# A change to a kernel

A Trainium2 kernel in Tile. Each change is traced through the code before it is run; then its result is given, and at the end why.

## The inputs

From the reference program:

~~~python
D_MODEL = 1024
BATCH = 1
SEQ = 512
DEPTH = 2
LRU_WIDTH = D_MODEL // 2
LRU_BLOCKS = 8
LRU_BLOCK = LRU_WIDTH // LRU_BLOCKS
CONV_WIDTH = 4
LRU_C = 8.0
RET_HEADS = 8
RET_DIM = 64
RET_WIDTH = RET_HEADS * RET_DIM
RET_CHUNK = 128
RET_THETA = 10000.0
AB_IN = 2 * LRU_WIDTH + 4 * RET_WIDTH
AB_OUT = LRU_WIDTH + RET_WIDTH
NSA_HEADS = 16
NSA_KV_GROUPS = 4
NSA_HEAD_DIM = 64
NSA_REP = NSA_HEADS // NSA_KV_GROUPS
KV_WIDTH = NSA_KV_GROUPS * NSA_HEAD_DIM
CMP_LEN = 32
CMP_STRIDE = 16
SLC_LEN = 64
SLC_TOPK = 16
WINDOW = 512
NSA_QBLOCK = 32
ROPE_THETA = 500000.0
ROT_DIM = NSA_HEAD_DIM // 4
NSA_IN = NSA_HEADS * NSA_HEAD_DIM + 6 * KV_WIDTH + 3 * NSA_HEADS
FFN_HIDDEN = ((8 * D_MODEL // 3 + 255) // 256) * 256
EPS = 1e-6
NEG = -1e30
BIG = 1e30
N_EVEN = (DEPTH + 1) // 2
N_ODD = DEPTH // 2
kernel_name = 'hybrid_rglru_retention_nsa'
~~~

The reference program's inputs, by name, type and shape:

~~~text
x: float32 [1, 512, 1024]
attn_norm: float32 [2, 1024]
ab_w_in: float32 [1, 1024, 3072]
conv_w: float32 [1, 4, 512]
conv_b: float32 [1, 512]
gate_a_w: float32 [1, 8, 64, 64]
gate_a_b: float32 [1, 512]
gate_x_w: float32 [1, 8, 64, 64]
gate_x_b: float32 [1, 512]
lru_lambda: float32 [1, 512]
ab_w_out: float32 [1, 1024, 1024]
nsa_w_in: float32 [1, 1024, 2608]
cmp_pe_k: float32 [1, 32, 64]
cmp_k_w1: float32 [1, 2048, 64]
cmp_k_w2: float32 [1, 64, 64]
cmp_pe_v: float32 [1, 32, 64]
cmp_v_w1: float32 [1, 2048, 64]
cmp_v_w2: float32 [1, 64, 64]
nsa_w_out: float32 [1, 1024, 1024]
ffn_norm: float32 [2, 1024]
ffn_w1: float32 [2, 1024, 2816]
ffn_w3: float32 [2, 1024, 2816]
ffn_w2: float32 [2, 2816, 1024]
final_norm: float32 [1024]
~~~

## The kernel

This version passes the check below. Parts that the changes do not touch are left out, as marked.

~~~python
# ... lines 1 to 4 stand in the diff
from concourse import mybir
F32 = mybir.dt.float32
F32R = mybir.dt.float32r
AF = mybir.ActivationFunctionType
ALU = mybir.AluOpType
AX = mybir.AxisListType
PSUM = bass.MemoryType.PSUM
P = 128
D = 1024
S = 512
NT = S // P
KD = D // P
LW = 512
RH = 8
RD = 64
H = 16
G = 4
R = 4
DH = 64
FH = 2816
NH = FH // P
CL = 32
CS = 16
NC = (S - CL) // CS + 1
# ... lines 29 to 35 stand in the diff
        e = ctx.enter_context
        self.const = e(tc.tile_pool(name="const", bufs=1))
# ... lines 38 to 52 stand in the diff
        return self.gr.tile(shape, dt, tag="g2", name=name)
    def s1(self, shape, name, dt=F32):
        return self.sm.tile(shape, dt, tag="sm", name=name)
    def psA(self, name):
        return self.pa.tile([P, 512], F32, tag="a", name=name)
    def psB(self, name):
        return self.pb.tile([P, 512], F32, tag="b", name=name)
    def psC(self, name):
        return self.pc.tile([P, 512], F32, tag="c", name=name)
# ... lines 62 to 99 stand in the diff
        return hi, lo
    def put_hg(self, hg, k, h, gcol):
        nc = self.nc
# ... lines 103 to 108 stand in the diff
        nc = self.nc
        if k == 0:
            nc.scalar.activation(self.acc[:, c], h, AF.Square)
            return
        sq = self.g2([P, S], name="sq")[:, c]
# ... lines 114 to 117 left out
    def stat_r(self, tiles=range(NT), last=None):
        nc = self.nc
        n = len(tiles)
        ps = self.psC("ps_stat")
        for j, part in enumerate([self.acc] if last is None else [self.acc, last]):
            for i, t in enumerate(tiles):
                nc.tensor.matmul(ps[:, i:i + 1], part[:, t * P:(t + 1) * P] if j == 0 else part[:, i * P:(i + 1) * P], self.ones[:, 0:1], start=(j == i == 0),
                                 stop=(i == n - 1 and (j == 1 or last is None)))
        ms = self.s1([P, NT], "ms")[:, 0:n]
        nc.vector.tensor_scalar(ms, ps[:, 0:n], 1.0 / D, EPS, op0=ALU.mult, op1=ALU.add)
        r = self.const.tile([P, NT], F32, tag="rtok", name="rtok", bufs=2)[:, 0:n]
        nc.gpsimd.tensor_tensor(r, ms, self.mhalf[:, 0:n], op=ALU.pow)
        return r
    def stat_bc(self, r):
        n = r.shape[1]
        pb = self.psC("ps_rbc")
# ... lines 134 to 136 left out
    def stat_rb(self, r):
        rb = self.const.tile([P, S], F32, tag="rbc", name="rbc", bufs=1)
        self.nc.scalar.copy(rb, self.stat_bc(r))
        return rb
# ... lines 141 to 144 left out
        self.ones = c.tile([P, 8], F32, name="ones")
# ... lines 146 to 155 left out
        self.gain = [v[:, 8 * i:8 * i + 8] for i in range(5)]
# ... lines 157 to 160 left out
        self.ident = c.tile([P, P], F32, name="ident")
# ... lines 162 to 168 left out
        def take(n):
            nonlocal o
            t = self.tab[:, o:o + n]
            o += n
            return t
# ... lines 174 to 187 left out
    def softplus(self):
        nc = self.nc
        V = nc.vector
# ... lines 191 to 193 left out
        V.tensor_tensor(az, z, self.lam, op=ALU.max)
# ... lines 195 to 197 left out
        V.tensor_scalar(den, ex, 2.0, None, op0=ALU.add)
        V.reciprocal(den, den)
        V.tensor_tensor(s, ex, den, op=ALU.mult)
        V.tensor_tensor(s2, s, s, op=ALU.mult)
        terms = 9
# ... lines 203 to 206 left out
        V.tensor_tensor(acc, acc, s, op=ALU.mult)
        V.tensor_scalar(rel, z, 0.0, None, op0=ALU.max)
        V.scalar_tensor_tensor(acc, acc, 2.0, rel, op0=ALU.mult, op1=ALU.add)
        p4, m8 = t("p4"), t("m8")
        V.tensor_scalar(p4, acc, 4.0, None, op0=ALU.mult)
        V.tensor_scalar(m8, acc, -8.0, None, op0=ALU.mult)
        return p4, m8
# ... lines 214 to 220 stand in the diff
        self.setup()
        hg = self.new_hg()
# ... lines 223 to 246 stand in the diff
                T.matmul(px[m], wl[:, c], HH(k), start=False, stop=False)
                T.matmul(px[m], wh[:, c], HL(k), start=False, stop=(k == KD - 1))
            if k == KD - 2:
                r = self.stat_r()
        rb = self.stat_rb(r)
# ... lines 252 to 256 left out
        for m in range(4):
# ... lines 258 to 263 left out
            for ax, dst, bias in ((0, tt, self.gab), (1, iv, self.gxb)):
                pg = self.psC("ps_gate")
                T.matmul(pg, self.gw[m // 2][:, m % 2, ax, :], c, start=True, stop=True)
                last = A.activation(dst[:, m, :], pg, AF.Sigmoid, bias=bias[:, m:m + 1])
        rdec = {}
        for nm, dec in (("q", self.qdec), ("k", self.kdec)):
            t = self.const.tile([P, NT, RH], F32, name="rdec_" + nm)
# ... lines 271 to 292 stand in the diff
                    b = self.g2([P, S], name="b_qk")
                    bv, ev, dv = (x.rearrange("p (h z d) -> p h z d", z=2, d=32) for x in (b, e, dst[:, t, :]))
                    sn = self.rsin[:, t:t + 1, :].broadcast_to([P, RH, 32])
                    for z in range(2):
                        V.tensor_tensor(bv[:, :, z, :], ev[:, :, 1 - z, :], sn, op=ALU.mult)
                    for z, op in ((0, ALU.subtract), (1, ALU.add)):
                        V.tensor_tensor(dv[:, :, z, :], dv[:, :, z, :], bv[:, :, z, :], op=op)
                yield t
        def lru():
            es = []
            for m in range(4):
# ... lines 304 to 312 left out
                V.tensor_scalar(t, t, -1.0, 1.0, op0=ALU.mult, op1=ALU.add)
                yield
            for m in range(4):
                e, t, u = es[m], tt[:, m, :], iv[:, m, :]
                self.after(A.activation(e, e, AF.Sqrt, scale=-1.0), tanh)
                Q.tensor_tensor(u, u, e, op=ALU.mult)
# ... lines 319 to 339 stand in the diff
            Q.tensor_tensor(y, y, xc[:, m, :], op=ALU.mult)
            A.copy(lruH[:, m, :], y)
            V.tensor_tensor(lruL[:, m, :], y, lruH[:, m, :].bitcast(F32), op=ALU.subtract)
        for _ in project("g"):
            pass
        h = self.h = [self.b8([P, 4, S], name="h") for _ in range(2)]
        for k in range(KD):
            nc.sync.dma_start(h[k // 4][:, k % 4, :], a["xT"][k])
        ret = self.retention_out(oT, tok["g"])
# ... lines 349 to 365 stand in the diff
    def retention_core(self, tok):
        nc = self.nc
        V, A, Q, T = nc.vector, nc.scalar, nc.gpsimd, nc.tensor
        zs = None
        for t in range(NT):
            qt, kt, vt = (tok[n][:, t, :] for n in "qkv")
            tr = {}
            for n, src in (("q", qt), ("k", kt)):
                pt = self.psC("ps_tr")
# ... lines 375 to 379 left out
            for par in range(2):
# ... lines 381 to 384 left out
                sx = self.g2([P, 4, P], name="sT")
# ... lines 386 to 419 left out
    def retention_out(self, o, g):
        nc = self.nc
        V, A, Q, T = nc.vector, nc.scalar, nc.gpsimd, nc.tensor
        retH = self.b8([P, 4, S], F32R, name="retH")
        retL = self.b8([P, 4, S], F32R, name="retL")
        for t in range(NT):
            Q.tensor_tensor(g[:, t, :], g[:, t, :], o[:, t, :], op=ALU.mult)
            pt = self.psC("ps_tr")
            for p in range(4):
                T.transpose(pt[:, p * P:(p + 1) * P], g[:, t, p * P:(p + 1) * P], self.ident)
            p4 = pt.rearrange("p (a b) -> p a b", a=4)
            oh, ol = retH[:, :, t * P:(t + 1) * P], retL[:, :, t * P:(t + 1) * P]
            A.copy(oh, p4)
            V.tensor_tensor(ol, p4, oh.bitcast(F32), op=ALU.subtract)
        return retH, retL
    def after(self, inst, dep):
        self.tc.add_manual_dep(
# ... lines 437 to 505 stand in the diff
            for _ in late:
                pass
            late = self.final(c, last)
        for _ in late:
            pass
        return hn
    def rope(self, x, n, cos, sin):
        V, Q = self.nc.vector, self.nc.gpsimd
# ... lines 514 to 518 left out
        V.tensor_tensor(c, v, cs, op=ALU.mult)
        V.tensor_tensor(s, v, sn, op=ALU.mult)
# ... lines 521 to 523 left out
        self.nc.scalar.activation(dst, src.unsqueeze(2).broadcast_to(list(dst.shape)), AF.Copy, scale=scale)
    def load_gates(self):
        nc = self.nc
        raw = self.g2([P, KD, 48], name="wg_raw")
# ... lines 528 to 533 left out
    def layer1(self, hg):
        nc, a, tc = self.nc, self.a, self.tc
        V, A, Q, T = nc.vector, nc.scalar, nc.gpsimd, nc.tensor
# ... lines 537 to 539 left out
        A.copy(self.triNeg, self.tneg)
        hdram = self.dram.tile([KD, P, S], F32, name="hdram")
        for k in range(KD):
            nc.sync.dma_start(hdram[k], self.h[k // 4][:, k % 4, :])
        cw = self.b8([P, 2, 16, DH], name="cw1")
# ... lines 545 to 562 stand in the diff
            T.matmul(ps[0:96, :], wg(k), HH(k), start=(k == 0), stop=(k == KD - 1))
            if k < KD - 1:
                T.matmul(ps[0:48, :], wg(k)[:, 0:48], HL(k), start=False, stop=False)
            if k == KD - 2:
# ... lines 567 to 580 stand in the diff
            T.transpose(pt[:, t * 96:(t + 1) * 96], gf[0:96, t * P:(t + 1) * P], self.ident[0:96, 0:96])
        gate = self.const.tile([P, NT, 48], F32, name="gate")
        p4 = pt[:, 0:NT * 96].rearrange("p (t z c) -> p t z c", t=NT, z=2)
        A.copy(gate, p4[:, :, 0])
        V.tensor_tensor(gate, p4[:, :, 1], gate, op=ALU.add)
        for t in range(NT):
            A.activation(gate[:, t, :], gate[:, t, :], AF.Sigmoid, scale=r[:, t:t + 1])
        r8 = self.const.tile([P, NT], F32, name="r8")
        V.tensor_scalar(r8, r, DH ** -0.5, None, op0=ALU.mult)
        T2 = [self.b8([P, G, S], name="t2") for _ in range(2)]
# ... lines 591 to 602 stand in the diff
                self.twice(kv, ps[:, x * G * DH:(x + 1) * G * DH].rearrange("p (g d) -> p g d", g=G), r[:, t:t + 1])
                kvs.append(kv.rearrange("p g z d -> p (g z d)"))
            def turn(t=t, kvs=kvs):
                for x in range(2):
                    pt = self.psC("ps_tr")
                    for g in range(G):
                        T.transpose(pt[:, g * P:(g + 1) * P], kvs[x][:, g * P:(g + 1) * P], self.ident)
                    p4 = pt.rearrange("p (g c) -> p g c", g=G)
# ... lines 611 to 617 stand in the diff
                ps = self.psC("ps_c")
                n = G * NC
                for m in range(16):
                    T.matmul(ps[0:DH, 0:n], cw[:, x, m, :], T2[x][:, :, 2 * m:2 * m + CS * (NC - 1) + 1:CS], start=(m == 0), stop=(m == 15))
                cb = cbias[x]
                hid = self.g2([P, G, 32], name="hid")
                V.memset(hid[0:DH], 0.0)
                A.activation(hid[0:DH, :, 0:NC], ps[0:DH, 0:n].rearrange("p (g n) -> p g n", g=G), AF.Gelu_apprx_tanh, bias=cb[0:DH])
                p2 = self.psC("ps_c2")
                T.matmul(p2[:, 0:DH], hid[0:DH], c2[0:DH, x, 0:DH], start=True, stop=True)
                if x:
                    vc = self.const.tile([P, P], F32R, name="vc")
                    A.copy(vc[:, 0:DH], p2[:, 0:DH])
                    V.tensor_tensor(vc[:, DH:P], p2[:, 0:DH], vc[:, 0:DH].bitcast(F32), op=ALU.subtract)
                    continue
                kc = self.g2([P, 2, DH], name="kc")
                self.twice(kc.unsqueeze(1), p2[:, 0:DH].unsqueeze(1), 1.0)
                self.rope(kc, 2, self.ccos, self.csin)
                pt = self.psC("ps_tr")
                T.transpose(pt[:, 0:P], kc.rearrange("p z d -> p (z d)"), self.ident)
                kc2 = self.const.tile([P, G, 2, 32], F32R, name="kc2")
                p3 = pt[:, 0:P].rearrange("p (g n) -> p g n", g=G)
                A.copy(kc2[:, :, 0], p3)
# ... lines 641 to 653 stand in the diff
                kf = ks.rearrange("p g z d -> p (g z d)")
                vp = ps[:, G * DH:].rearrange("p (g d) -> p g d", g=G)
                vh, vl = vv[:, t, :, 0:DH], vv[:, t, :, DH:P]
                A.activation(vh, vp, AF.Copy, scale=r[:, t:t + 1])
                V.scalar_tensor_tensor(vl, vp, r[:, t:t + 1], vh.bitcast(F32), op0=ALU.mult, op1=ALU.subtract)
                def turn(b=b, t=t, kf=kf):
                    pt = self.psC("ps_tr")
                    for g in range(G):
                        T.transpose(pt[:, g * P:(g + 1) * P], kf[:, g * P:(g + 1) * P], self.ident)
                    p4 = pt.rearrange("p (g c) -> p g c", g=G)
                    for gp in range(2):
# ... lines 665 to 671 stand in the diff
        qlate = self.b8([P, 2, H, DH], name="qlate")
        stacked = set()
        def stack(t, qf, c):
            pt = self.psC("ps_tr")
            for p in range(4):
                T.transpose(pt[:, p * P:(p + 1) * P], qf[:, p * P:(p + 1) * P], self.ident)
            p4 = pt.rearrange("p (g c) -> p g c", g=4)
            for par in range(2):
                hi, lo = (slice(0, DH), slice(DH, P))[::1 - 2 * par]
                hs = QS[t][:, 8 * c + par:8 * c + 8:2, :]
# ... lines 682 to 708 stand in the diff
            self.plan("w1o", u, 2048)
        self.plan_ffn(1)
# ... lines 711 to 726 stand in the diff
    def attention(self, QS, stack, stacked, qlate, halves, KH, KL, VV, kc2, vc, gate, OH, OL, fill):
        nc = self.nc
        V, A, Q, T = nc.vector, nc.scalar, nc.gpsimd, nc.tensor
        cmp_pt = {}
        out_ps = {}
        def compressed(i):
# ... lines 733 to 738 left out
            for half in range(2):
                ps = self.psA("ps_s")
                ph = ps.rearrange("p (r g z n) -> p r g z n", r=R, g=2, z=2)
# ... lines 742 to 804 left out
            u.nm = self.sm.tile([P, 2], F32, tag="nm", name="nm")
# ... lines 806 to 857 left out
        tiles = halves[0] + halves[1]
        units = [make(i, g, bs) for i in tiles for g in range(G) for bs in (((0,), (1,)) if i >= 2 else ((0, 1),))]
# ... lines 860 to 914 left out
        while pend:
            block_v(*pend.pop(0))
        while side:
            advance()
        for i, g in list(out_ps):
# ... lines 920 to 928 stand in the diff
        t0 = c.start // P
        r = self.stat_r(range(t0, t0 + n), last)
        yield
        pb = self.stat_bc(r)
        yield
# ... lines 934 to 939 left out
    def run(self):
        hg = self.layer0()
# ... lines 942 to 946 left out
        hg = self.ffn(0, hg, self.gain[2])
# ... lines 948 to 950 left out
        hg = self.layer1(hg)
        if self.upto == 2:
            return
        self.ffn(1, hg, None, want_hg=False)
# ... lines 955 to 976 left out
    return np.ascontiguousarray(np.concatenate(cols, axis=1).astype(f))
def pack(i):
# ... lines 979 to 997 left out
    fm = lambda w, mk: c(w.reshape(w.shape[0] // P, P, -1, mk, P).transpose(2, 1, 3, 0, 4).reshape(w.shape[1] // P // mk, P, -1))
    tm = lambda w: c(w.reshape(2, 4, P, -1, 512).transpose(3, 0, 2, 1, 4).reshape(-1, P, 2048))
    sec = lambda n: w[:, n * 512:(n + 1) * 512]
    o["w0t"] = tm(np.concatenate([sec(n) for n in (1, 2, 3, 4, 0, 5)], axis=1))
    wo = i["ab_w_out"][0]
# ... lines 1003 to 1011 stand in the diff
    o["w1o"] = fm(i["nsa_w_out"][0], 2)
    o["cw1"] = c(np.stack([i["cmp_%s_w1" % n][0].reshape(16, P, DH).transpose(1, 0, 2) for n in "kv"], axis=1))
    c2 = np.zeros((P, 2, DH + 16), f)
    for x, n in enumerate("kv"):
        c2[:DH, x, :DH] = i["cmp_%s_w2" % n][0]
# ... lines 1017 to 1031 left out
~~~

## The check

Each version is built for the chip and then run in the instruction-level simulator with its race detector on. The run must end, and the outputs must be finite and agree with the reference within bounds. A version can fail by a data race, a semaphore race, a deadlock, NaN or inf, wrong values, a read of memory that it has not written, or a refusal by the build. The simulator fills memory that was never written with NaN and refuses most reads of bytes that still belong to an earlier tile. Tile gives a tile its slot at its first write; tiles of one tag take their slots in the order in which the code first writes them, while other ready work may be reordered; a deadlock over slots is found when the kernel is built.

## Change 1, to the kernel above

~~~diff
--- before.py
+++ after.py
@@ -1,4 +1,5 @@
 from contextlib import ExitStack
+from functools import partial
 import numpy as np
 import concourse.bass as bass
 import concourse.tile as tile
@@ -29,7 +30,18 @@
 ROT = 16
 EPS = 1e-6
 NEG = -1e30
-QUADS = ((0, 4), (4, 4), (8, 3))
+NSET = 6
+BUFS_W = 4
+class Weights:
+    def __init__(self, trunk, part):
+        self.trunk, self.part, self.parts = trunk, part, []
+    def at(self, a, b):
+        n = self.part
+        i = a // n
+        assert (b - 1) // n == i
+        while len(self.parts) <= i:
+            self.parts.append(self.trunk.next_part())
+        return tuple(x[:, a - n * i:b - n * i] for x in self.parts[i])
 class Trunk:
     def __init__(self, ctx, tc, a, out, dbg=None, upto=99):
         self.tc, self.nc, self.a, self.out, self.dbg, self.upto = tc, tc.nc, a, out, dbg or {}, upto
@@ -38,15 +50,16 @@
         self.big = e(tc.tile_pool(name="big", bufs=13))
         self.gr = e(tc.tile_pool(name="gr", bufs=12))
         self.sm = e(tc.tile_pool(name="sm", bufs=12))
-        self.wr = e(tc.tile_pool(name="wr", bufs=2))
-        self.wh = e(tc.tile_pool(name="wh", bufs=3))
-        self.wl = e(tc.tile_pool(name="wl", bufs=3))
+        self.wr = e(tc.tile_pool(name="wr", bufs=BUFS_W))
+        self.wh = e(tc.tile_pool(name="wh", bufs=BUFS_W))
+        self.wl = e(tc.tile_pool(name="wl", bufs=BUFS_W))
         self.pa = e(tc.tile_pool(name="pa", bufs=4, space=PSUM))
         self.pb = e(tc.tile_pool(name="pb", bufs=2, space=PSUM))
         self.pc = e(tc.tile_pool(name="pc", bufs=2, space=PSUM))
         self.dram = e(tc.tile_pool(name="dram", bufs=1, space=bass.MemoryType.DRAM))
-        self.units = []
-        self.ready = []
+        self.sources, self.loaded, self.streams, self.ready = [], [], [], []
+        self.n_loaded = self.n_freed = 0
+        self.ahead = 3
     def b8(self, shape, dt=F32, name="b8"):
         return self.big.tile(shape, dt, tag="b8", name=name)
     def g2(self, shape, dt=F32, name="g2"):
@@ -62,38 +75,107 @@
     def tap(self, name, ap):
         if name in self.dbg:
             self.nc.sync.dma_start(self.dbg[name], ap)
-    def plan(self, name, idx, n):
-        self.units.append((self.a[name][idx], n))
-    def blank(self):
-        src, n = self.units.pop(0)
-        w = self.wr.tile([P, 2048], F32, tag="wr", name="wr")
-        hi = self.wh.tile([P, 2048], F32R, tag="wh", name="whi")
-        lo = self.wl.tile([P, 2048], F32R, tag="wl", name="wlo")
-        return w[:, 0:n], src, hi, lo
-    def split(self, w, hi, lo, c):
-        self.nc.scalar.copy(hi[:, c], w[:, c])
-        self.nc.vector.tensor_tensor(lo[:, c], w[:, c], hi[:, c].bitcast(F32), op=ALU.subtract)
-    def fetch(self):
-        with self.tc.high_priority(offset=10):
-            w, src, hi, lo = self.blank()
+    def raw(self):
+        return self.wr.tile([P, 2048], F32, tag="wr", name="wr")
+    def pair(self):
+        return tuple(p.tile([P, 1024], F32R, tag=t, name=n) for p, t, n in ((self.wh, "wh", "whi"), (self.wl, "wl", "wlo")))
+    def load(self):
+        while self.sources and self.n_loaded < self.n_freed + BUFS_W:
+            src, n = self.sources.pop(0)
+            w = self.raw()[:, 0:n]
             self.nc.sync.dma_start(w, src)
-            n, k = w.shape[1], 4
-            for i in range(k):
-                self.split(w, hi, lo, slice(i * n // k, (i + 1) * n // k))
-        self.ready.append((hi, lo))
+            self.loaded.append(w)
+            self.n_loaded += 1
+    def freed(self):
+        self.n_freed += 1
+        self.load()
+    def take(self):
+        self.load()
+        return self.loaded.pop(0)
+    def split(self, x):
+        n = x.shape[1]
+        hi, lo = (t[:, 0:n] for t in self.pair())
+        k = 2 if n > 512 else 1
+        for i in range(k):
+            c = slice(i * n // k, (i + 1) * n // k)
+            self.nc.scalar.copy(hi[:, c], x[:, c])
+        self.nc.vector.tensor_tensor(lo, x, hi.bitcast(F32), op=ALU.subtract)
+        return hi, lo
+    def plan(self, name, idx, n, part=1024):
+        self.sources.append((self.a[name][idx], n))
+        def parts():
+            w = self.take()
+            for c in range(0, n, part):
+                yield self.split(w[:, c:c + part])
+            self.freed()
+        self.streams.append(parts())
+    def plan_set(self, name, idx, n):
+        for j in range(4):
+            self.sources.append((self.a[name][idx + (j,)], n))
+        Q = self.nc.gpsimd
+        def parts():
+            b11, b21 = self.take(), self.take()
+            h = [slice(c, min(c + 1024, n)) for c in range(0, n, 1024)]
+            sub = lambda o, x, y: Q.tensor_tensor(o, x, y, op=ALU.subtract)
+            b12 = None
+            for c in h:
+                yield self.split(b11[:, c])
+                b12 = self.take() if b12 is None else b12
+                sub(b11[:, c], b12[:, c], b11[:, c])
+            b22 = self.take()
+            for c in h:
+                yield self.split(b21[:, c])
+            for c in h:
+                sub(b12[:, c], b22[:, c], b12[:, c])
+            for c in h:
+                yield self.split(b11[:, c])
+                sub(b11[:, c], b22[:, c], b11[:, c])
+            for c in h:
+                yield self.split(b11[:, c])
+                sub(b21[:, c], b21[:, c], b11[:, c])
+            self.freed()
+            for x in (b22, b12, b21):
+                for c in h:
+                    yield self.split(x[:, c])
+                self.freed()
+        self.streams.append(parts())
     def prefetch(self, n):
-        while self.units and len(self.ready) < n:
-            self.fetch()
-    def unit(self, ahead=2):
-        self.prefetch(1 + ahead)
+        while self.streams and len(self.ready) < n:
+            with self.tc.high_priority(offset=10):
+                x = next(self.streams[0], None)
+            if x is None:
+                self.streams.pop(0)
+            else:
+                self.ready.append(x)
+    def next_part(self):
+        self.prefetch(1 + self.ahead)
         return self.ready.pop(0)
-    def mm3(self, ps, terms, first=True, last=True):
-        mm = self.nc.tensor.matmul
+    def unit(self, part=1024):
+        return Weights(self, part)
+    def mm3(self, ps, terms, first=True, last=True, onto=False):
+        mm = partial(self.nc.tensor.matmul, skip_group_check=onto)
         n = len(terms)
         for k, (ah, al, bh, bl) in enumerate(terms):
             mm(ps, ah, bh, start=(first and k == 0), stop=False)
             mm(ps, ah, bl, start=False, stop=False)
             mm(ps, al, bh, start=False, stop=(last and k == n - 1))
+    def stream_t(self, HH, HL, name="ps_t"):
+        w = [self.unit(), self.unit()]
+        ps = [self.psA(name) for _ in range(4)]
+        for i in range(4):
+            for t in range(4):
+                c = slice(t * P, (t + 1) * P)
+                terms = []
+                for k in (2 * i, 2 * i + 1):
+                    wk = w[k // 4].at(k % 4 * S, (k % 4 + 1) * S)
+                    if name == "ps_y":
+                        terms.append((wk[0][:, c], wk[1][:, c], HH(k), HL(k)))
+                    else:
+                        terms.append((HH(k)[:, c], HL(k)[:, c], wk[0], wk[1]))
+                self.mm3(ps[t], terms, i == 0, i == 3)
+                if i == 3:
+                    yield t, ps[t]
+                yield 4 * i + t, None
     def new_hg(self):
         hi = [self.b8([P, 4, S], F32R, name="hgh") for _ in range(2)]
         lo = [self.b8([P, 4, S], F32R, name="hgl") for _ in range(2)]
@@ -103,6 +185,75 @@
         hi, lo = hg[0][k // 4][:, k % 4, :], hg[1][k // 4][:, k % 4, :]
         nc.scalar.activation(hi, h, AF.Copy, scale=gcol)
         nc.vector.scalar_tensor_tensor(lo, h, gcol, hi.bitcast(F32), op0=ALU.mult, op1=ALU.subtract)
+    def new_sg(self):
+        t = lambda *n: self.b8([P, *n], F32R, name="sg")
+        return t(2, 4, 256), [t(4, 2, 256) for _ in range(2)], [[t(2, 4, 256) for _ in range(2)] for _ in range(2)]
+    def sg_at(self, sg, n, p, c):
+        i = int(n[-1])
+        if n == "A11":
+            return tuple(sg[0][:, z, p, c] for z in range(2))
+        if n[0] == "A":
+            return tuple(sg[1][z][:, p, 0 if n == "A12" else 1, c] for z in range(2))
+        return tuple(sg[2][z][p // 2][:, p % 2, i - 1, c] for z in range(2))
+    def put_sg(self, sg, k, h, gain):
+        V, A = self.nc.vector, self.nc.scalar
+        x = self.g2([P, 2, 256], name="xg")
+        A.activation(x.rearrange("p t s -> p (t s)"), h, AF.Copy, scale=gain[:, k:k + 1])
+        p = k // 2
+        def put(hi, lo, v):
+            A.copy(hi, v)
+            V.tensor_tensor(lo, v, hi.bitcast(F32), op=ALU.subtract)
+        if k % 2 == 0:
+            self.even = x
+            put(*(sg[0][:, z, p, :] for z in range(2)), x[:, 0])
+            return
+        x, y = self.even, x
+        put(*(sg[1][z][:, p] for z in range(2)), y)
+        u, v = (self.g2([P, 2, 256], name="sx") for _ in range(2))
+        V.tensor_tensor(u[:, 0], x[:, 1], y[:, 1], op=ALU.add)
+        V.tensor_tensor(u[:, 1], u[:, 0], x[:, 0], op=ALU.subtract)
+        V.tensor_tensor(v[:, 0], x[:, 0], x[:, 1], op=ALU.subtract)
+        V.tensor_tensor(v[:, 1], y[:, 0], u[:, 1], op=ALU.subtract)
+        for i, w in ((0, u), (2, v)):
+            put(*(sg[2][z][p // 2][:, p % 2, i:i + 2] for z in range(2)), w)
+    def strassen(self, sg, n, after, last):
+        nc = self.nc
+        V, A = nc.vector, nc.scalar
+        w = self.unit()
+        ps = {}
+        rest = {}
+        def keep(b, name, i, r):
+            c = rest[name, i] = self.g2([P, S], name="part")[:, 0:n]
+            A.activation(c, ps[b, i][:, 0:n], AF.Copy, scale=r())
+        def add(b, name, i, r):
+            c = rest.pop((name, i))
+            V.scalar_tensor_tensor(c, ps[b, i][:, 0:n], r(), c, op0=ALU.mult, op1=ALU.add)
+            after(name, i, c)
+        R = lambda t: (lambda: self.rtok[:, t:t + 1])
+        for j, (b, op) in enumerate((("X", "A11"), ("Y", "A12"), ("V", "S1"), ("X", "S2"), ("V", "S4"), ("X", "S3"), ("Z", "A22"))):
+            last(j)
+            if j == 1:
+                for i in range(2):
+                    keep("X", "11", i, R(i))
+            first = j in (0, 1, 2, 6)
+            for i in range(2):
+                if first:
+                    ps[b, i] = self.psA("ps_" + b) if b in "XV" else self.psB("ps_" + b)
+                o = ps[b, i][:, 0:n]
+                self.mm3(o, [self.sg_at(sg, op, p, slice(i * P, (i + 1) * P)) + w.at((j * 4 + p) * n, (j * 4 + p + 1) * n) for p in range(4)], first, True, j in (3, 4, 5))
+                if j == 1:
+                    add("Y", "11", i, R(i))
+                elif j == 2:
+                    keep("V", "22", i, R(2 + i))
+                elif j == 3:
+                    keep("X", "12", i, R(i))
+                elif j == 4:
+                    add("V", "12", i, R(i))
+                elif j == 5:
+                    keep("X", "21", i, R(2 + i))
+                    add("X", "22", i, R(2 + i))
+                elif j == 6:
+                    add("Z", "21", i, R(2 + i))
     def stat_start(self):
         self.acc = self.const.tile([P, S], F32, tag="acc", name="acc", bufs=1)
     def stat_add(self, k, h, c=slice(0, S), last_apart=False):
@@ -214,7 +365,7 @@
     def layer0(self):
         nc, a = self.nc, self.a
         V, A, Q, T = nc.vector, nc.scalar, nc.gpsimd, nc.tensor
-        for u in range(12):
+        for u in range(2, 12):
             self.plan("w0t", u, 2048)
         for u in range(4):
             self.plan("w0o", u, 2048)
@@ -223,24 +374,26 @@
         HH = lambda k: hg[0][k // 4][:, k % 4, :]
         HL = lambda k: hg[1][k // 4][:, k % 4, :]
         xin = [self.b8([P, 4, S], name="xin") for _ in range(2)]
-        wx = [self.blank() for _ in range(2)]
+        raws = [self.raw() for _ in range(2)]
+        wx = [self.pair() for _ in range(4)]
         self.stat_start()
         for k in range(KD):
             x = xin[k // 4][:, k % 4, :]
-            w, src, hi, lo = wx[k // 4]
             c = slice((k % 4) * S, (k % 4 + 1) * S)
-            nc.sync.dma_start(w[:, c], src[:, c])
+            w = raws[k // 4][:, c]
+            hi, lo = (t[:, (k % 2) * S:(k % 2 + 1) * S] for t in wx[k // 2])
+            nc.sync.dma_start(w, a["w0t"][k // 4][:, c])
             nc.sync.dma_start(x, a["xT"][k])
-            nc.scalar.copy(hi[:, c], w[:, c])
+            nc.scalar.copy(hi, w)
             self.put_hg(hg, k, x, self.gain[0][:, k:k + 1])
-            nc.vector.tensor_tensor(lo[:, c], w[:, c], hi[:, c].bitcast(F32), op=ALU.subtract)
+            nc.vector.tensor_tensor(lo, w, hi.bitcast(F32), op=ALU.subtract)
         for k in range(KD):
             self.stat_add(k, xin[k // 4][:, k % 4, :])
-        wx = [tuple(v.rearrange("p (k c) -> p k c", k=4) for v in u[2:]) for u in wx]
+        self.n_loaded, self.n_freed = 2, 2
         self.setup2()
         px = [self.psA("ps_x") for _ in range(3)] + [self.psB("ps_x")]
         for k in range(KD):
-            wh, wl = (w[:, k % 4, :] for w in wx[k // 4])
+            wh, wl = (w[:, (k % 2) * S:(k % 2 + 1) * S] for w in wx[k // 2])
             for m in range(4):
                 c = slice(m * P, (m + 1) * P)
                 T.matmul(px[m], wh[:, c], HH(k), start=(k == 0), stop=False)
@@ -271,22 +424,21 @@
             V.tensor_tensor(t, dec, r.unsqueeze(2).broadcast_to([P, NT, RH]), op=ALU.mult)
             rdec[nm] = t
         tok = {}
-        def units():
-            return [tuple(x.rearrange("p (k c) -> p k c", k=4) for x in self.unit()) for _ in range(2)]
         def project(nm):
             dst = tok[nm] = self.b8([P, NT, S], name="tok_" + nm)
-            w = units()
-            for t in range(NT):
-                ps = self.psA("ps_t")
-                tc_ = slice(t * P, (t + 1) * P)
-                self.mm3(ps, [(HH(k)[:, tc_], HL(k)[:, tc_], w[k // 4][0][:, k % 4, :], w[k // 4][1][:, k % 4, :]) for k in range(KD)])
+            turns = []
+            for t, ps in self.stream_t(HH, HL):
+                if ps is None:
+                    yield t
+                    continue
                 if nm == "v":
                     A.activation(dst[:, t, :], ps, AF.Copy, scale=r[:, t:t + 1])
                 elif nm == "g":
                     A.activation(dst[:, t, :], ps, AF.Silu, scale=r[:, t:t + 1])
                 else:
                     e = self.g2([P, S], name="e_qk")
-                    V.tensor_tensor(e.rearrange("p (h d) -> p h d", h=RH), ps.rearrange("p (h d) -> p h d", h=RH), rdec[nm][:, t, :].unsqueeze(2).broadcast_to([P, RH, RD]), op=ALU.mult)
+                    with self.tc.high_priority(offset=60):
+                        V.tensor_tensor(e.rearrange("p (h d) -> p h d", h=RH), ps.rearrange("p (h d) -> p h d", h=RH), rdec[nm][:, t, :].unsqueeze(2).broadcast_to([P, RH, RD]), op=ALU.mult)
                     e4 = e.rearrange("p (x d) -> p x d", d=32)
                     d4 = dst[:, t, :].rearrange("p (x d) -> p x d", d=32)
                     Q.tensor_tensor(d4, e4, self.rcos[:, t:t + 1, :].broadcast_to([P, 2 * RH, 32]), op=ALU.mult)
@@ -319,21 +471,18 @@
                 V.tensor_tensor_scan(xc[:, m, :], t, u, 0.0, op0=ALU.mult, op1=ALU.add)
                 yield
         steps = lru()
-        plan = [0, 2, 2, 2, 2]
         for nm in "qkv":
             for t in project(nm):
-                for _ in range(plan.pop(0) if plan else 0):
+                if t % 2:
                     next(steps, 0)
         for _ in steps:
             pass
         oT = self.retention_core(tok)
         lruH = self.b8([P, 4, S], F32R, name="lruH")
         lruL = self.b8([P, 4, S], F32R, name="lruL")
-        w = units()
-        for m in range(4):
-            c = slice(m * P, (m + 1) * P)
-            ps = self.psA("ps_y")
-            self.mm3(ps, [(w[k // 4][0][:, k % 4, c], w[k // 4][1][:, k % 4, c], HH(k), HL(k)) for k in range(KD)])
+        for m, ps in self.stream_t(HH, HL, "ps_y"):
+            if ps is None:
+                continue
             y = self.g2([P, S], name="y")
             V.tensor_tensor(y, ps, rb, op=ALU.mult)
             A.activation(y, y, AF.Gelu_apprx_tanh)
@@ -349,17 +498,17 @@
         hg = None
         for half, (oh, ol) in enumerate(((lruH, lruL), ret)):
             if half:
-                hg = self.new_hg()
+                hg = self.new_sg()
                 self.stat_start()
             for m in range(8):
                 if m % 4 == 0:
-                    wh, wl = (w.rearrange("p (m k c) -> p m k c", m=4, k=4) for w in self.unit())
+                    w = self.unit()
                 ps = self.psA("ps_f")
-                self.mm3(ps, [(wh[:, m % 4, k, :], wl[:, m % 4, k, :], oh[:, k, :], ol[:, k, :]) for k in range(4)])
+                self.mm3(ps, [w.at((m % 4 * 4 + k) * P, (m % 4 * 4 + k + 1) * P) + (oh[:, k, :], ol[:, k, :]) for k in range(4)])
                 hm = h[m // 4][:, m % 4, :]
                 V.tensor_tensor(hm, ps, hm, op=ALU.add)
                 if half:
-                    self.put_hg(hg, m, hm, self.gain[1][:, m:m + 1])
+                    self.put_sg(hg, m, hm, self.gain[1])
                     self.stat_add(m, hm)
         self.tap("h0", h[0])
         return hg
@@ -437,69 +586,109 @@
             getattr(inst, "ins", inst), getattr(dep, "ins", dep).name,
             mybir.DependencyInfo(mybir.DependencyClass.NoSync, mybir.DependencyReason.DATA), reason="table order")
     def plan_ffn(self, layer):
-        for half in range(2):
-            for j in range(11):
-                self.plan("wff%d" % layer, half * 11 + j, 2048)
-            for m in range(8):
-                self.plan("w2_%d" % layer, half * 8 + m, 11 * P)
-    def ffn(self, layer, hg, gain_next, want_hg=True):
+        for ph in range(3):
+            for j in range(2):
+                if 2 * ph + j < 5:
+                    self.plan_set("wff%d" % layer, (2 * ph + j,), 2048)
+                else:
+                    self.plan_set("wfg%d" % layer, (), 1024)
+            for j in range(2):
+                if ph < 2 or j == 0:
+                    self.plan("w2a%d" % layer, 2 * ph + j, 2048)
+                else:
+                    self.plan("w2b%d" % layer, 0, 1024)
+            for j in range(2):
+                if ph < 2:
+                    self.plan("w2c%d" % layer, 2 * ph + j, 2048)
+                else:
+                    self.plan("w2d%d" % layer, j, 1536, 768)
+    def ffn(self, layer, sg, gain_next, want_hg=True):
         nc = self.nc
         V, A, Q, T = nc.vector, nc.scalar, nc.gpsimd, nc.tensor
-        HH = lambda k: hg[0][k // 4][:, k % 4, :]
-        HL = lambda k: hg[1][k // 4][:, k % 4, :]
         h = self.h
-        r = rb = None
+        self.rtok = None
         hn = None
-        for half in range(2):
-            gh = [None] * 11
-            gl = [None] * 11
-            for q0, n in QUADS:
-                ghq = self.b8([P, 4, S], F32R, name="gh")
-                glq = self.b8([P, 4, S], F32R, name="gl")
-                for j in range(q0, q0 + n):
-                    wh, wl = (w.rearrange("p (u k c) -> p u k c", u=2, k=KD) for w in self.unit())
-                    pu, pv = self.psA("ps_u"), self.psA("ps_v")
-                    for ps, u in ((pu, 0), (pv, 1)):
-                        self.mm3(ps, [(wh[:, u, k, :], wl[:, u, k, :], HH(k), HL(k)) for k in range(KD)])
-                        if r is None:
-                            r = self.stat_r()
-                    if rb is None:
-                        rb = self.stat_rb(r)
-                    s = self.g2([P, S], name="s")
-                    V.tensor_tensor(s, pu, rb, op=ALU.mult)
-                    A.activation(s, s, AF.Silu)
-                    v = self.g2([P, S], name="v")
-                    V.tensor_tensor(v, pv, rb, op=ALU.mult)
-                    Q.tensor_tensor(v, v, s, op=ALU.mult)
-                    gh[j], gl[j] = ghq[:, j - q0, :], glq[:, j - q0, :]
-                    A.copy(gh[j], v)
-                    V.tensor_tensor(gl[j], v, gh[j].bitcast(F32), op=ALU.subtract)
-            if half and want_hg:
+        later = []
+        def flush(j):
+            while later and later[0][0] <= j:
+                later.pop(0)[1]()
+        for ph in range(3):
+            gs = []
+            for q in range(2):
+                n = S if 2 * ph + q < 5 else S // 2
+                nj = n // P
+                g = [self.b8([P, 4, S], F32R, name="g" + x) for x in "hl"]
+                gs.append((g, nj))
+                vals = {}
+                def turn(t, v, g=g, nj=nj):
+                    pt = self.psC("ps_tr")
+                    for j in range(nj):
+                        T.transpose(pt[:, j * P:(j + 1) * P], v[:, j * P:(j + 1) * P], self.ident)
+                    p4 = pt[:, 0:nj * P].rearrange("p (j c) -> p j c", j=nj)
+                    hi, lo = (x[:, 0:nj, t * P:(t + 1) * P] for x in g)
+                    A.copy(hi, p4)
+                    V.tensor_tensor(lo, p4, hi.bitcast(F32), op=ALU.subtract)
+                def after(name, i, c):
+                    if name[1] == "2":
+                        A.activation(c, c, AF.Silu)
+                    t = 2 * (name[0] == "2") + i
+                    if t not in vals:
+                        vals[t] = c
+                        return
+                    u = vals.pop(t)
+                    Q.tensor_tensor(c, c, u, op=ALU.mult)
+                    later.append((6 if t < 2 else 8, partial(turn, t, c)))
+                def before(j):
+                    if j == 1 and self.rtok is None:
+                        self.rtok = self.stat_r()
+                    flush(j)
+                flush(7)
+                later[:] = [(j - 7, f) for j, f in later]
+                self.strassen(sg, n, after, before)
+            if ph == 2 and want_hg:
                 self.load_gates()
                 hn = self.new_hg()
-            if half:
+            if ph == 2:
                 self.stat_start()
             tail = []
-            for m in range(8):
-                wh, wl = (w[:, 0:11 * P].rearrange("p (j c) -> p j c", j=11) for w in self.unit())
+            def part(ps, q, first, last, w, c=slice(0, S)):
+                (gh, gl), n = gs[q]
+                self.mm3(ps, [w(j) + (gh[:, j, c], gl[:, j, c]) for j in range(n)], first, last)
+            def done(m, ps):
                 hm = h[m // 4][:, m % 4, :]
-                if half and not want_hg and m >= 6:
-                    tail.append((m, wh, wl, hm))
-                    continue
-                ps = self.psB("ps_2")
-                self.mm3(ps, [(wh[:, j, :], wl[:, j, :], gh[j], gl[j]) for j in range(11)])
                 V.tensor_tensor(hm, ps, hm, op=ALU.add)
-                if half:
+                if ph == 2:
                     if want_hg:
                         self.put_hg(hn, m, hm, gain_next[:, m:m + 1])
                     self.stat_add(m, hm)
+            flush(7)
+            w = [self.unit(), self.unit()]
+            ps = [self.psA("ps_2") for _ in range(4)]
+            nj = [gs[q][1] for q in range(2)]
+            at = lambda w, i: w.at(i * P, i * P + P)
+            for m in range(4):
+                part(ps[m], 0, True, False, lambda j: at(w[0], m * nj[0] + j))
+                if m == 2:
+                    flush(99)
+            for m in range(4):
+                part(ps[m], 1, False, True, lambda j: at(w[1], m * nj[1] + j))
+                done(m, ps[m])
+            w = self.unit(sum(nj) * P)
+            for m in range(4, 8):
+                if ph == 2 and not want_hg and m >= 6:
+                    tail.append((m, h[m // 4][:, m % 4, :]))
+                    continue
+                p2 = self.psA("ps_2")
+                for q in range(2):
+                    part(p2, q, q == 0, q == 1, lambda j: at(w, (m - 4) * sum(nj) + q * nj[0] + j))
+                done(m, p2)
         late = iter(())
         for c in (slice(0, S // 2), slice(S // 2, S)) if tail else ():
-            for m, wh, wl, hm in tail:
+            for m, hm in tail:
                 ps = self.psB("ps_2")[:, c]
-                for j in range(11):
-                    self.mm3(ps, [(wh[:, j, :], wl[:, j, :], gh[j][:, c], gl[j][:, c])], j == 0, j == 10)
-                    if (m, j) in ((6, 4), (6, 9), (7, 0)):
+                for q in range(2):
+                    part(ps, q, q == 0, q == 1, lambda j: at(w, (m - 4) * sum(nj) + q * nj[0] + j), c)
+                    if q == 0 or m == 6:
                         next(late, 0)
                 V.tensor_tensor(hm[:, c], ps, hm[:, c], op=ALU.add)
                 last = self.stat_add(m, hm[:, c], c, True)
@@ -545,18 +734,21 @@
         nc.gpsimd.dma_start(cw, a["cw1"])
         c2 = self.const.tile([P, 2, DH + 16], F32, name="cw2")
         nc.gpsimd.dma_start(c2, a["cw2"])
-        def pe_bias(x):
+        def pe_weights(x):
             t = self.b8([P, 16, DH], name="pew")
             Q.tensor_tensor(t, cw[:, x], c2[:, x, DH:DH + 16].unsqueeze(2).broadcast_to([P, 16, DH]), op=ALU.mult)
             w = self.g2([P, DH], name="pes")
             V.tensor_reduce(w, t.rearrange("p m d -> p d m"), axis=AX.X, op=ALU.add)
+            return w
+        def pe_bias(x):
             pb = self.psC("ps_cb")
-            T.matmul(pb[0:DH, 0:1], w, self.ones[:, 0:1], start=True, stop=True)
+            T.matmul(pb[0:DH, 0:1], pes[x], self.ones[:, 0:1], start=True, stop=True)
             cb = self.s1([P, 1], "cb")
             A.copy(cb[0:DH], pb[0:DH, 0:1])
             return cb
         HH = lambda k: hg[0][k // 4][:, k % 4, :]
         HL = lambda k: hg[1][k // 4][:, k % 4, :]
+        pes = [pe_weights(x) for x in range(2)]
         wg = lambda k: self.wg[k // 4][:, k % 4, :]
         ps = self.psA("ps_g")
         for k in range(KD):
@@ -567,14 +759,9 @@
                 T.matmul(ps[0:48, :], wg(KD - 1)[:, 0:48], HL(KD - 1), start=False, stop=False)
         gf = self.g2([P, S], name="gf")
         A.copy(gf[0:96, :], ps[0:96, :])
-        def proj(t, w):
-            c = slice(t * P, (t + 1) * P)
-            ps = self.psA("ps_t")
-            self.mm3(ps, [(HH(k)[:, c], HL(k)[:, c], w[k // 4][0][:, k % 4, :], w[k // 4][1][:, k % 4, :]) for k in range(KD)])
-            return ps
-        units = lambda: [tuple(x.rearrange("p (k c) -> p k c", k=4) for x in self.unit()) for _ in range(2)]
-        w = units()
-        ahead = proj(0, w)
+        first = self.stream_t(HH, HL)
+        for _ in range(4):
+            next(first)
         r = self.stat_r()
         pt = self.psC("ps_tr")
         for t in range(NT):
@@ -591,12 +778,16 @@
         KH, KL = ([self.b8([P, 2, 2, S], F32R, name="k" + n) for _ in range(2)] for n in "hl")
         VV = []
         deferred = []
-        def flush():
-            while deferred:
-                deferred.pop(0)()
-        for t in range(NT):
-            ps = proj(t, w) if t else ahead
-            flush()
+        now = 0
+        def flush(lag=3):
+            nonlocal now
+            now += 1
+            while deferred and deferred[0][0] <= now - lag:
+                deferred.pop(0)[1]()
+        for t, ps in first:
+            if ps is None:
+                flush()
+                continue
             kvs = []
             for x in range(2):
                 kv = self.g2([P, G, 2, DH], name="kv")
@@ -611,7 +802,7 @@
                     (A.copy if x else V.tensor_copy)(T2[x][0:DH, :, t * P:(t + 1) * P], p4[0:DH])
                     s0 = 1 if t == 0 else 0
                     A.copy(T2[x][DH:P, :, t * P + s0 - 1:(t + 1) * P - 1], p4[DH:P, :, s0:])
-            deferred.append(turn)
+            deferred.append((now, turn))
         def compress():
             cbias = [pe_bias(x) for x in range(2)]
             for x in range(2):
@@ -641,13 +832,13 @@
                 V.tensor_tensor(kc2[:, :, 1], p3, kc2[:, :, 0].bitcast(F32), op=ALU.subtract)
             return kc2, vc
         for b in range(2):
-            w = units()
             vv = self.b8([P, NT, G, P], F32R, name="vv")
-            for t in range(NT):
-                ps = proj(t, w)
-                flush()
-                if b == t == 0:
-                    kc2, vc = compress()
+            for t, ps in self.stream_t(HH, HL):
+                if ps is None:
+                    flush()
+                    if b == 0 and t == 9:
+                        kc2, vc = compress()
+                    continue
                 ks = self.g2([P, G, 2, DH], name="ks")
                 self.twice(ks, ps[:, 0:G * DH].rearrange("p (g d) -> p g d", g=G), r[:, t:t + 1])
                 self.rope(ks.rearrange("p g z d -> p (g z) d"), 2 * G, self.pcos[:, t, :], self.psin[:, t, :])
@@ -665,7 +856,7 @@
                         dh, dl = (x[gp][:, b, :, t * P:(t + 1) * P] for x in (KH, KL))
                         A.copy(dh, p4[:, 2 * gp:2 * gp + 2])
                         V.tensor_tensor(dl, p4[:, 2 * gp:2 * gp + 2], dh.bitcast(F32), op=ALU.subtract)
-                deferred.append(turn)
+                deferred.append((now, turn))
             VV.append(vv)
         halves = ((2, 3), (1, 0))
         QS = {t: self.b8([P, H, P], F32R, name="qs") for t in halves[0]}
@@ -682,27 +873,34 @@
                 A.copy(hs[hi], p4[hi])
                 V.tensor_tensor(hs[lo], p4[hi], hs[hi].bitcast(F32), op=ALU.subtract)
             stacked.add((t, c))
-        def queries(c, w, ts):
+        def by_tile(w, ts):
             for t in ts:
                 ps = self.psA("ps_t")
                 cc = slice(t * P, (t + 1) * P)
-                terms = [(HH(k)[:, cc], HL(k)[:, cc], w[k // 4][0][:, k % 4, :], w[k // 4][1][:, k % 4, :]) for k in range(KD)]
                 for k0 in range(0, KD, 2):
-                    self.mm3(ps, terms[k0:k0 + 2], k0 == 0, k0 == KD - 2)
+                    self.mm3(ps, [(HH(k)[:, cc], HL(k)[:, cc]) + w[k // 4].at(k % 4 * S, (k % 4 + 1) * S) for k in (k0, k0 + 1)], k0 == 0, k0 == KD - 2)
+                    yield t, None
+                flush(0)
+                yield t, ps
+        def queries(c, tiles):
+            for t, ps in tiles:
+                if ps is None:
+                    if c == 0:
+                        flush()
                     yield
-                flush()
+                    continue
                 late = t in halves[1]
                 qt = qlate[:, halves[1].index(t), 8 * c:8 * c + 8, :] if late else self.g2([P, 8, DH], name="qt")
                 A.activation(qt, ps.rearrange("p (h d) -> p h d", h=8), AF.Copy, scale=r8[:, t:t + 1])
                 self.rope(qt, 8, self.pcos[:, t, :], self.psin[:, t, :])
                 if not late:
-                    deferred.append(lambda t=t, qt=qt: stack(t, qt.rearrange("p h d -> p (h d)"), c))
+                    deferred.append((now, lambda t=t, qt=qt: stack(t, qt.rearrange("p h d -> p (h d)"), c)))
                 yield
-            flush()
-        for _ in queries(0, units(), halves[0] + halves[1]):
+            if c:
+                flush(0)
+        for _ in queries(0, self.stream_t(HH, HL)):
             pass
-        w = units()
-        fill = queries(1, w, halves[0] + halves[1])
+        fill = queries(1, by_tile([self.unit(), self.unit()], halves[0] + halves[1]))
         OH, OL = ([self.b8([P, 4, S], F32R, name="o" + n) for _ in range(2)] for n in "hl")
         self.attention(QS, stack, stacked, qlate, halves, KH, KL, VV, kc2, vc, gate, OH, OL, fill)
         for u in range(4):
@@ -711,16 +909,16 @@
         h = self.h = [self.b8([P, 4, S], name="h") for _ in range(2)]
         for k in range(KD):
             nc.sync.dma_start(h[k // 4][:, k % 4, :], hdram[k])
-        hn = self.new_hg()
+        hn = self.new_sg()
         self.stat_start()
         for m in range(KD):
             if m % 2 == 0:
-                wh, wl = (w.rearrange("p (m k c) -> p m k c", m=2, k=8) for w in self.unit(ahead=2))
+                w = self.unit()
             ps = self.psA("ps_p")
-            self.mm3(ps, [(wh[:, m % 2, k, :], wl[:, m % 2, k, :], OH[k // 4][:, k % 4, :], OL[k // 4][:, k % 4, :]) for k in range(8)])
+            self.mm3(ps, [w.at((m % 2 * 8 + k) * P, (m % 2 * 8 + k + 1) * P) + (OH[k // 4][:, k % 4, :], OL[k // 4][:, k % 4, :]) for k in range(8)])
             hm = h[m // 4][:, m % 4, :]
             V.tensor_tensor(hm, ps, hm, op=ALU.add)
-            self.put_hg(hn, m, hm, self.gain[3][:, m:m + 1])
+            self.put_sg(hn, m, hm, self.gain[3])
             self.stat_add(m, hm)
         self.tap("h2", h[0])
         return hn
@@ -920,9 +1118,7 @@
             for _ in finish(i, g):
                 pass
     def probs(self):
-        n = self.nprob = getattr(self, "nprob", -1) + 1
-        pool, tag = ((self.wr, "wr"), (self.wh, "wh"), (self.wr, "wr"), (self.wl, "wl"))[n % 4]
-        return pool.tile([P, 2048], F32, tag=tag, name="prob")
+        return self.wr.tile([P, 2048], F32, tag="wr", name="prob")
     def final(self, c, last):
         nc = self.nc
         n = (c.stop - c.start) // P
@@ -1003,9 +1199,15 @@
     o["w0o"] = c(np.concatenate([fm(wo[:LW], 4), fm(wo[LW:], 4)]))
     for l in range(2):
         a, b, w2 = i["ffn_w1"][l], i["ffn_w3"][l], i["ffn_w2"][l]
-        ab = np.stack([a, b]).reshape(2, KD, P, NH, P)
-        o["wff%d" % l] = c(ab.transpose(3, 2, 0, 1, 4).reshape(NH, P, 2048))
-        o["w2_%d" % l] = c(w2.reshape(2, 11, P, 8, P).transpose(0, 3, 2, 1, 4).reshape(16, P, 11 * P))
+        blocks = lambda c: np.stack([v.reshape(4, 2, P, -1)[:, z, :, c].transpose(1, 0, 2).reshape(P, -1) for v, z in ((b, 0), (b, 1), (a, 0), (a, 1))])
+        o["wff%d" % l] = c(np.stack([blocks(slice(512 * q, 512 * q + 512)) for q in range(5)]))
+        o["wfg%d" % l] = c(blocks(slice(2560, FH)))
+        t2 = w2.reshape(NH, P, 8, P)
+        w2u = lambda j, m: t2[slice(*j)][:, :, slice(*m)].transpose(1, 2, 0, 3).reshape(P, -1)
+        o["w2a%d" % l] = c(np.stack([w2u((4 * q, 4 * q + 4), (0, 4)) for q in range(5)]))
+        o["w2b%d" % l] = c(w2u((20, 22), (0, 4))[None])
+        o["w2c%d" % l] = c(np.stack([w2u((8 * ph, 8 * ph + 8), (4 + 2 * q, 6 + 2 * q)) for ph in range(2) for q in range(2)]))
+        o["w2d%d" % l] = c(np.stack([w2u((16, 22), (4 + 2 * q, 6 + 2 * q)) for q in range(2)]))
     w = i["nsa_w_in"][0]
     o["w1t"] = tm(np.concatenate([w[:, 1024:2560].reshape(D, 3, 512).reshape(D, -1), w[:, :1024]], axis=1))
     o["w1g"] = c(w[:, 2560:].reshape(KD, P, 48).transpose(1, 0, 2).reshape(P, -1))
~~~

### Trace

1. Hunks in order.
- Header: `partial`, `BUFS_W = 4`, class `Weights`; `QUADS` goes.
- Pools: `wr` goes from 2 to 4 slots; `wh`/`wl` from 3 of 2048 to 4 of 1024.
- Weight path: `raw`, `pair`, `load`, `freed`, `split`, `plan`, `plan_set`, `prefetch`, `next_part`.
- `mm3` gains `onto`; `stream_t` opens four `psA` banks.
- `new_sg`, `sg_at`, `put_sg`, `strassen`: seven b8 tiles, `psA` X and V, `psB` Y and Z.
- layer0: first load through `raws`/`wx`; `project` and y stream; `put_sg`.
- `ffn`: three phases, transposing `turn`s through `psC`.
- layer1: lagged `flush`, `pe_weights`, `compress` at `t == 9`, `by_tile`.
- `probs` on `wr` only; `pack` gives new arrays.

2. Space. `wr` was 2×8 KiB and `wh`+`wl` 6×8, so 64 KiB. Now 4×8 plus 8×4 KiB, again 64. No growth.

3. Is the seven-product algebra right? `put_sg` swaps with `x, y = self.even, x`, so x holds even k and y odd k; index 0 of the middle dim is tokens 0–255. S1 = A21+A22, S2 = S1−A11, S3 = A11−A21, S4 = A12−S2. `put` stores S1, S2 at 0, 1 and S3, S4 at 2, 3, and `sg_at` reads `i - 1`. In `plan_set`, b11 becomes B12−B11 = T1, b12 becomes B22−B12 = T3, b11 then B22−T1 = T2, b21 becomes B21−T2 = −T4. Parts come out as B11, B21, T1, T2, B22, T3, −T4, and are met by A11, A12, S1, S2, S4, S3, A22. This is Winograd's pairing.

4. Do the sums land? X is P1, copied to "11"; Y adds P2, giving C11. V is S1·T1, copied to "22". X adds S2·T2 and is copied to "12"; V adds S4·B22, and `add("V", "12")` completes C12. X adds S3·T3; it is kept as "21" and added into "22". Z holds −P4 and finishes C21. Row scales are `R(i)` for row 1 and `R(2 + i)` for row 2. The blocks are `(b,0),(b,1),(a,0),(a,1)`, so column 2 is w1, matching `if name[1] == "2"` with Silu. Closed by count.

5. Accumulating after a read: `first = j in (0, 1, 2, 6)` starts each bank once; j = 3, 4, 5 use `start=False`. On PSUM the Trainium skill says that bits, once set by a matmul, make a later one without the first flag add, and that a synchronised mid-group read is permitted. Each `psA` tile is a full bank, so no other group clears it. ACT and DVE reads of X against PE writes are same-bank pairs that Tile serialises. X and V take 4 `psA` banks, Y or Z 2 `psB` banks.

6. Part indices. n=512: `(j * 4 + p) * n` for j=3, p=3 is 7680 to 8192, part 7, second of T2. n=256: 1024 columns per operand, one part each. `w2c`: `(m - 4) * 8` blocks, one part of 1024 per m; `w2d`: 6·128 = 768 with `part` 768. `w2u` stores (p, m, j, c), which is `m * nj + j`. `w2b` holds 8 blocks in one part. All agree.

7. Can pairs deadlock? `next_part` holds four ready parts before popping. In `strassen` the list asks for parts 2j and 2j+1 before any matmul, so part 2j+4 is traced while 2j is unread: five tiles over 4 slots. The write of 2j+4 waits for the matmuls of op j. Those need only parts 2j and 2j+1, written earlier, plus `psA` or `psB`; no later `wh` write is among their inputs. Other ready work may go ahead, so there is a delay and no cycle.

8. `by_tile` rereads all four parts for each t. That is four live pairs in four slots; the question is whether a fifth is prefetched. `w1o` is planned after `self.attention(...)`, so these are the final streams at that point, provided the left-out planning of `w1t` gives ten units. `while self.streams` then stops.

9. Raw slots. `plan_set` holds four raws at once. The preceding generator runs to its `freed()` before the next starts, so `n_loaded < n_freed + BUFS_W` lets all four load. b11 is freed after `sub(b21[:, c], b21[:, c], b11[:, c])`, its last access. layer0 sets both counters to 2 for its own two. The subtractions run on GpSimd from SBUF only, which is legal.

10. b8 slots, 13. The end of layer0 has lruH, lruL, retH, retL, two h and seven sg: 13. `ffn`: 7+2+4 = 13. The next phase's g waits for this phase's w2 matmuls, which precede it. `hn` first appears after the last `strassen`, when seven sg slots come free. End of layer1: OH/OL 4, h 2, sg 7, again 13. Tight but it fits.

11. `later`. Entries 6, 6 are flushed at j=6; entries 8, 8 become 1, 1 and flush at j=1 of the next q, or by `flush(99)` before `part(ps[m], 1, ...)`. `turn` binds `g=g, nj=nj`, so the rebinding of `nj` to a list cannot reach it. g2 tiles in one pass peak near 6 to 8 of 12.

12. `rtok` is set in `before(1)` ahead of the first `keep`, and phases 1 and 2 reuse it. `acc` restarts only at `ph == 2`, and m=0 seeds it.

13. layer1 lag. kv turns appended at N..N+3 are all run by the second None of stream b=0, ahead of `compress` at `t == 9`. `pes` stays in g2 until then: 2 plus 6 kv plus rope temporaries, under 12.

14. After `queries(0, ...)` the entries for tiles 2 and 3 are younger than the lag, and `if c: flush(0)` skips them. Is QS then read unwritten in `attention`? `stacked.add((t, c))` records readiness, and `by_tile` runs `flush(0)` on its first tile; the list is first-in first-out, so (2,0) and (3,0) are stacked before any c=1 entry. The lines of `attention` that consult `stacked` are left out. If they test c=0 or c=1 before use, the fill is advanced and this holds; nothing printed shows an ungated read.

15. `probs` draws from the four `wr` slots. At attention start at most one raw is still unsplit, and the first step of `fill` asks for that last part. How many probs are alive together is left out.

16. Weighing. Algebra, indices, PSUM flags and slot counts all close. The riskiest new access is the read of QS for c=0, which rests on `flush(0)` in `by_tile` and the `stacked` set; next come the five pairs over four slots in `strassen`, closed by the matmuls needing nothing written later. The forecast is that the version should pass, with the remaining doubt in the unprinted attention lines.

Verdict before the run: it passes the check (chance of passing: 80 in 100).

### Result

The version passed the check. It also gave the right result on a Trainium2 chip.

## Why change 1 passed

A near version read memory that it had not written, or went out of bounds:

~~~text
RuntimeError: Attempt to read data for sbuf tensor gh_1829 (id: 232) accessed memory that's potentially conflicting with
  - lruL_1158 (line 63, 
~~~

From that version to this one (the hunks that bear on the fault; 10 others are left out):

~~~diff
--- before.py
+++ after.py
@@ -634,5 +638,5 @@
                     u = vals.pop(t)
                     Q.tensor_tensor(c, c, u, op=ALU.mult)
-                    later.append(((6 if t < 2 else 8), lambda: turn(t, c)))
+                    later.append((6 if t < 2 else 8, partial(turn, t, c)))
                 def before(j):
                     if j == 1 and self.rtok is None:
~~~

The easiest place to break is the deferred transpose. `turn` is redefined for each `q`, and the entries of tokens 256 to 511 (`t` 2 and 3) are still queued when that happens: they carry 8, survive `flush(7)`, become 1 in `later[:] = [(j - 7, f) for j, f in later]`, and run at j = 1 of the next pass. `later.append((6 if t < 2 else 8, partial(turn, t, c)))` fetches the function while its own pass runs, so the defaults `g=g, nj=nj` belong to the right group.

The near version queued `lambda: turn(t, c)`. There `t` and `c` are fixed per call of `after`, but `turn` is looked up at the flush. By then it names the second pass's function, so the first group's last two token tiles go into the second group's `g`. Columns 256 to 511 of the first `gh` and `gl` stay unwritten, and `part` with q = 0 reads all 512.

That fits the message: a read of `gh_1829` meets bytes of `lruL_1158`, an earlier tile. That it is the first group's `gh` is likely; the message does not say. Ten other hunks are not printed; the note above the diff counts them as not bearing on the fault. The deciding rule, the late lookup of a closure's free name, is a rule of Python, and the two printed lines differ in just that.

The trace in hindsight. The forecast was right, but the decisive spot was only half closed. Step 11 follows the entries 8, 8 to j = 1 of the next `q` correctly, then rests on "`turn` binds `g=g, nj=nj`". Those defaults protect only once the right `turn` is held; `partial(turn, t, c)` holds it, and no step names that.

Recounting the other numbers: 64 KiB before and after, parts 2j to 2j+4 over four slots, 13 b8 slots, 768-column parts of `w2d`, lagged turns finished by the second `None` of b = 0.

Steps 8, 14 and 15 rest partly on left-out lines. The pass settles their doubts for this check: the `w1t` planning, the use of `stacked`, the number of live probs.

To carry over. When a change queues closures that run after a loop has redefined the function or names they use, check which names are fixed at queueing and which are looked up at the call. Defaults on the inner function do not help if its own name is looked up late.
